# A change to a kernel

A Trainium2 kernel in raw Bass. Each change is traced through the code before it is run; then its result is given, and at the end why.

## The inputs

From the reference program:

~~~python
D_MODEL = 1024
BATCH = 1
SEQ = 1024
DEPTH = 1
HEAD_DIM = 64
Q_BLOCK = 128
EPS = 1e-6
A_HEADS = 8
A_W = A_HEADS * HEAD_DIM
B_HEADS = 8
B_W = B_HEADS * HEAD_DIM
B_Q_RANK = 256
B_KV_RANK = 128
IDX_HEADS = 8
IDX_DIM = 32
IDX_TOPK_MAX = 256
C_GROUPS = ((128, 1), (512, 4), (2048, 16))
C_HEADS_PER_GROUP = 4
C_HEADS = C_HEADS_PER_GROUP * len(C_GROUPS)
C_W = C_HEADS * HEAD_DIM
IN_WIDTHS = (A_W, A_W, A_W, A_HEADS, A_W,
             B_Q_RANK, B_KV_RANK, IDX_DIM, IDX_HEADS, B_W,
             C_W, C_W, C_W, C_W,
             D_MODEL, D_MODEL, D_MODEL)
D_IN = sum(IN_WIDTHS)
kernel_name = "hybrid_fox_dsa_dilated_gated"
F32 = jnp.float32
_drawn_inputs = setup_inputs
def setup_inputs(seed: int = 0) -> dict:
    key = jax.random.key(seed)
    ks = jax.random.split(key, 16)
    nrm = lambda k, shape, fan_in: jax.random.normal(k, shape, F32) * (fan_in ** -0.5)
    return {
        "x": jax.random.normal(ks[0], (BATCH, SEQ, D_MODEL), F32),
        "norm_g": 1.0 + 0.05 * jax.random.normal(ks[1], (DEPTH, D_MODEL), F32),
        "w_in": nrm(ks[2], (DEPTH, D_MODEL, D_IN), D_MODEL),
        "b_forget": 1.0 + 0.5 * jax.random.normal(ks[3], (DEPTH, A_HEADS), F32),
        "g_cq": 1.0 + 0.05 * jax.random.normal(ks[4], (DEPTH, B_Q_RANK), F32),
        "w_uq": nrm(ks[5], (DEPTH, B_Q_RANK, B_W), B_Q_RANK),
        "w_uq_idx": nrm(ks[6], (DEPTH, B_Q_RANK, IDX_HEADS * IDX_DIM), B_Q_RANK),
        "g_ckv": 1.0 + 0.05 * jax.random.normal(ks[7], (DEPTH, B_KV_RANK), F32),
        "w_ukv": nrm(ks[8], (DEPTH, B_KV_RANK, 2 * HEAD_DIM), B_KV_RANK),
        "w_a": nrm(ks[9], (DEPTH, A_W, D_MODEL), A_W),
        "w_b": nrm(ks[10], (DEPTH, B_W, D_MODEL), B_W),
        "w_c": nrm(ks[11], (DEPTH, C_W, D_MODEL), C_W),
        "w_o": nrm(ks[12], (DEPTH, D_MODEL, D_MODEL), D_MODEL),
        "final_g": 1.0 + 0.05 * jax.random.normal(ks[13], (D_MODEL,), F32),
    }
def setup_inputs(seed=0):
    import zlib
    import numpy as np
    out = dict(_drawn_inputs(seed))
    spreads = {}
    factors = {'g_ckv': 6.884}
    for name, (base, spread) in spreads.items():
        noise = np.random.default_rng([zlib.crc32(name.encode()), seed]).standard_normal(out[name].shape)
        drawn = base * np.exp(spread * noise) if base else spread * noise
        out[name] = __import__('jax').numpy.asarray(drawn.astype(out[name].dtype))
    for name, factor in factors.items():
        out[name] = (out[name] * factor).astype(out[name].dtype)
    return out
~~~

## The kernel

This version passes the check below. Parts that the changes do not touch are left out, as marked.

~~~python
from contextlib import ExitStack
import numpy as np
import concourse.bass as bass
from concourse import mybir
P = 128
D = 1024
T = 1024
KC = D // P
TB = T // P
HALF = 512
HD = 64
A_HEADS, B_HEADS, C_HEADS, IDX_HEADS = 8, 8, 12, 8
IDX_DIM = 32
# ... lines 14 to 17 left out
SCALE = HD ** -0.5
C_GROUPS = ((128, 1), (512, 4), (2048, 16))
# ... lines 20 to 23 left out
COL, at = {}, 0
# ... lines 25 to 29 left out
ALU = mybir.AluOpType
ACTF = mybir.ActivationFunctionType
# ... lines 32 to 42 stand in the diff
    plan, uses, blocks = [], [0] * 4, []
    count = {"ring": 0, "tp": 0, "hs": 0, "S": 0, "L": 0, "unit": 0, "z": 0, "zt": 0, "qk": 0}
    tiles, unit_of_tp, units_seen = {}, [], []
# ... lines 46 to 51 left out
    def nxt(name, n=1):
        count[name] += n
        return count[name] - n
    def step(kind, **kw):
        plan.append((kind, kw))
        return kw
# ... lines 58 to 65 left out
        for th in range(2):
# ... lines 67 to 70 left out
    def tile_pieces(kind, c, src, chunks=KC, **kw):
        u = [use(0), use(1)]
        tiles[kind, c] = u
        def read(th):
            name = kind[0] if kind[0] in "zgw" else kind
            if name == "z":
                share = ring()
                step("share", br=kw["br"], c=c, th=th, u=share)
                step("z", c=c, u=u, th=th, zn=nxt("z"), zt=nxt("zt"), share=share, **kw)
                if th:
                    split(kw["br"], c)
            elif kind == "ea":
                step("z_early", c=c, u=u, th=th, zt=nxt("zt"))
            else:
                if name in ("qa", "ka"):
                    kw["n"] = nxt("qk")
                step(name, c=c, u=u, th=th, **kw)
        for base in range(0, chunks, 4):
            nk = min(4, chunks - base)
            last = base + nk == chunks
            blocks.append(dict(kind=kind, nk=nk, c=c, base=base, last=last, done=u[1]))
            n = len(blocks) - 1
            for th in range(2):
                step("block", n=n, base=base, nk=nk, u=u[th], th=th, first=base == 0, last=last, src=src)
                if last:
                    later.append(lambda th=th: read(th))
                    if not defer[0]:
                        flush_later()
                yield
    def tile(*args, **kw):
        for _ in tile_pieces(*args, **kw):
            pass
    fill, owed = [], [0.0]
    def pump(pieces):
        owed[0] += pieces
        while owed[0] >= 1 and fill:
            owed[0] -= 1
            flush_later()
            try:
                next(fill[0])
            except StopIteration:
                fill.pop(0)
                owed[0] += 1
        if not fill:
            owed[0] = 0.0
# ... lines 116 to 120 left out
    picking += [(kind, i) for i in range(2, TB) for kind in ("ties", "mask")]
    def pick():
# ... lines 123 to 129 stand in the diff
            for f in before.get(s, []):
# ... lines 131 to 138 stand in the diff
                units[s - 2]["pv"] = ring()
# ... lines 140 to 146 stand in the diff
                    unit_of_tp.append(x)
# ... lines 148 to 160 stand in the diff
        units, before = [], {}
        for ch in range(NCH[br]):
# ... lines 163 to 167 left out
                    tiles["V" + br, ch, half] = ring()
# ... lines 169 to 171 left out
            before.setdefault(at + 1, []).append(v_turns)
            if br == "a":
                for i in range(4):
                    def bcast(h=2 * ch + i % 2, th=i // 2):
# ... lines 176 to 185 stand in the diff
    def share_turns(br):
        for half in range(2):
            step("share_turn", br=br, half=half, use=ring(), hs=nxt("hs"))
    def merge(br):
        n = NCH[br]
        early = EARLY if br == "a" else 0
        for c in range(early, n):
            for piece, _ in enumerate(tile_pieces("z" + br, c, "h", br=br)):
                for done in {0: (0,)}.get(piece, ()) if early and c == early else ():
                    shared(br, done)
# ... lines 196 to 208 stand in the diff
            step("x_turn", kc=kc, th=th, use=use(kc % 4), hs=nxt("hs"))
    step("phase", name="small")
# ... lines 211 to 213 left out
    for name, first, n in (("cq", 0, 2), ("ckv", 2, 1)):
# ... lines 215 to 225 left out
        step(kind, c=c, th=th, u=ring(), hs=nxt("hs"))
        low[kind, c] = count["hs"]
    for th in range(2):
# ... lines 229 to 244 left out
        for half in range(2):
# ... lines 246 to 259 left out
    while picking:
        pick()
    step("phase", name="a")
    attend("a", lambda: [tile_pieces("ea", c, "h") for c in range(EARLY)])
    step("phase", name="b")
# ... lines 265 to 271 stand in the diff
    pump(2)
    share_turns("b")
    flush()
    step("phase", name="o")
    first_wo = len(blocks)
    for half in range(2):
        for cc in range(KC):
            blocks.append(dict(kind="wo", nk=4, c=cc, half=half))
    step("final", first=first_wo, uses=list(uses), S=count["S"])
    return plan, blocks, dict(unit_of_tp=unit_of_tp, units=units_seen, tiles=tiles, first_wo=first_wo)
def hybrid_layer_kernel(nc, x, norm_g, w_in, b_forget, g_cq, w_uq, w_uq_idx, g_ckv, w_ukv, w_a, w_b, w_c, w_o, final_g,
                        out):
    plan, blocks, info = build_plan()
    tiles, units = info["tiles"], info["units"]
    with ExitStack() as ctx:
        def sb(name, shape, dt=F32, es=ctx):
# ... lines 288 to 292 left out
        hs = sb("hs", [P, 2, KC, T], F32R)
        w_raw = sb("w_raw", [P, RAW, 4, P])
        w_hl = sb("w_hl", [P, SPL, 2, 4, P], F32R)
        score = sb("score", [P, P * TB * (TB + 1) // 2])
# ... lines 297 to 299 left out
        tri_b = sb("tri_b", [P, P], BF16)
        c_tables = sb("c_tables", [P, 9 * HD])
        band, pairs = c_tables[:, 0:2 * P], c_tables[:, 2 * P:3 * P]
        stat = c_tables[:, 3 * P:9 * HD].rearrange("p (g b a h) -> p g b a h", g=3, b=TB, a=2)
# ... lines 304 to 307 left out
        den = wnat
        top8 = sb("top8", [P, 8])
        nmax = sb("nmax", [P, 8])
# ... lines 311 to 313 left out
        def at(kib, name, shape, dt=F32):
            with ExitStack() as es:
                if kib:
                    sb(name + "_below", [P, int(kib * 256)], F32, es)
                return sb(name, shape, dt, es)
# ... lines 319 to 331 left out
        Y = {"c": at(0, "yc", [P, 6, T]), "a": at(0, "ya", [P, 4, T]), "b": at(64, "yb", [P, 4, T])}
        Q = {"c": [at(k, f"qc{k}", [P, T]) for k in (24, 36)],
             "a": [at(k, f"qa{k}", [P, 2, T], F32R) for k in (80, 16)]}
        K = {"c": [at(k, f"kc{k}", [P, T]) for k in (28, 40)],
             "a": [at(k, f"ka{k}", [P, 2, T], F32R) for k in (88, 56)]}
# ... lines 337 to 343 stand in the diff
        bits, cand, keep, pos, val, thr, over, above, carry, need = (state[:, i, :] for i in range(10))
        pos, val, thr, over, need = (t.bitcast(F32) for t in (pos, val, thr, over, need))
        bmc = at(62, "bmc", [P, 2, 2 * P])
        negc = [at(k, f"negc{k}", [P, T]) for k in (44, 48, 52, 64)]
        khb, qb, srow = at(80, "khb", [P, 2, T], F32R), at(88, "qb", [P, 2, 2, HALF], F32R), at(76, "srow", [P, T])
# ... lines 349 to 351 left out
        shareC, selC = at(64, "shareC", [ROWS, T], F32R), at(68, "selC", [ROWS, C_HEADS, HD], F32R)
        YH = {"c": at(0, "ych", [P, 6, T], F32R), "a": at(0, "yah", [P, 4, T], F32R), "b": at(64, "ybh", [P, 4, T], F32R)}
        YL = {"c": at(24, "ycl", [P, 6, T], F32R), "a": at(16, "yal", [P, 4, T], F32R), "b": at(0, "ybl", [P, 4, T], F32R)}
# ... lines 355 to 364 stand in the diff
                  bank[2][:], bank[3][:], bank[0][:], bank[1][:]]
        qb_dram = nc.dram_tensor("qb_scratch", [B_HEADS // 2, 2, P, T], F32R, kind="Internal").ap()
        kb_dram = nc.dram_tensor("kb_scratch", [P, 2, T], F32R, kind="Internal").ap()
# ... lines 368 to 370 left out
        x_in = [sem(f"x_in{i}") for i in range(TB)]
# ... lines 372 to 376 left out
        bank_free = [sem(f"bank_free{i}") for i in range(4)]
        slot_full, slot_free, logit_ready = sem("slot_full"), sem("slot_free"), sem("logit_ready")
# ... lines 379 to 392 left out
        z_tanh, z_mul, mixed, early_done = sem("z_tanh"), sem("z_mul"), sem("mixed"), sem("early_done")
        kv_in, qb_in = sem("kv_in"), [sem(f"qb_in{i}") for i in range(2)]
        iq_in = [sem(f"iq_in{i}") for i in range(2)]
        m_high, m_low, o_full, o_free, res_ready = (sem(n) for n in ("m_high", "m_low", "o_full", "o_free", "res_ready"))
# ... lines 397 to 421 left out
        for n, b in enumerate(blocks):
# ... lines 423 to 428 left out
            elif kind == "small":
                src = [(0, cols(w_in[0], COL["fa"], 32)), (32, cols(w_in[0], COL["widx"], 32)),
                       (64, cols(w_in[0], COL["kidx"], 32)), (96, cols(w_in[0], COL["kidx"], 32))]
            elif kind in ("wa", "wb", "wc"):
                src = [(0, cols({"wa": w_a, "wb": w_b, "wc": w_c}[kind][0], c * P))]
            else:
                src = [(0, cols(w_in[0], COL["za" if kind == "ea" else kind] + (c if kind != "ckv" else 0) * P))]
            arrived[n % RAW] += 16 * len(src)
            loads.append((src, arrived[n % RAW]))
        def v_tokens(br, ch, t, b):
            g = ch // 2 if br == "c" else 0
            if g == 1:
                return t.rearrange("q (x r) -> q r x", r=4)[:, b // 2, (b % 2) * P:(b % 2 + 1) * P]
            return t[:, b * P:(b + 1) * P]
# ... lines 443 to 464 stand in the diff
        for kind, a in plan:
            steps.setdefault(kind, []).append(a)
        last_low = {"w" + br: max(z["hs"] for z in steps["z_split"] if z["br"] == br) + 1 for br in "cab"}
        split_of = {(z["br"], z["c"], z["th"]): z["hs"] for z in steps["z_split"]}
        mix_base = {"a": 0, "b": 2 * KC}
        b_low = max(r["hs"] for r in steps["rms_norm"]) + 2
        last_S, last_pv, last_logit = {}, {}, {}
# ... lines 472 to 478 stand in the diff
        shares = {"c": shareC, "a": rowsT, "b": rowsT}
# ... lines 480 to 484 left out
        def _(sp):
# ... lines 486 to 512 left out
            def then(ins):
                chain[0] += 1
                ins.then_inc(pool_consts, 1)
                pool.wait_ge(pool_consts, chain[0])
# ... lines 517 to 619 left out
        def _(pe):
            def split_product(out_, wh, wl, mh, ml, start, stop):
                pe.matmul(out_, wh, mh, start=start, stop=False)
                pe.matmul(out_, wh, ml, start=False, stop=False)
                return pe.matmul(out_, wl, mh, start=False, stop=stop)
            k = 0
            for kind, a in plan:
# ... lines 627 to 723 left out
                elif kind == "c_bcast":
# ... lines 725 to 727 left out
                    claim(pe, u)
# ... lines 729 to 735 stand in the diff
                                freed(pe, u)
# ... lines 737 to 739 left out
                    if last_slot(a) >= 2:
# ... lines 741 to 773 stand in the diff
                        claim(pe, grp["use"])
                        for j, (row, c) in enumerate(grp["parts"]):
# ... lines 776 to 778 left out
                elif kind == "pv":
                    for grp in a["groups"]:
                        freed(pe, grp["use"])
# ... lines 782 to 799 stand in the diff
                    if a["g"] == 0 and a["half"] == 0:
                        pe.wait_ge(slot_free, units_c[-1]["S"] + 1)
# ... lines 802 to 834 left out
                elif kind == "final":
                    pe.wait_ge(slot_free, a["S"])
                    for half in range(2):
# ... lines 838 to 841 left out
                        for cc, tb in order:
                            if half == 0 and tb == 0:
                                pe.wait_ge(m_low, cc + 1)
                                pe.wait_ge(w_low, a["first"] + cc + 1)
                            if half == 0 and cc == 0 and tb >= 4:
                                b = (2, 3, 0, 1)[tb - 4]
                                pe.wait_ge(bank_free[b], a["uses"][b])
                            if half == 1 and cc == 0:
                                pe.wait_ge(o_free, tb + 1)
# ... lines 851 to 858 stand in the diff
        @block.scalar
        def _(act):
# ... lines 861 to 863 left out
            def then(ins):
                chain[0] += 1
                ins.then_inc(act_chain, 1)
                act.wait_ge(act_chain, chain[0])
            def split_high(upto):
                while done[0] < min(upto, len(blocks)):
                    n = done[0]
                    b = blocks[n]
# ... lines 872 to 878 stand in the diff
                            block_done(act, n - SPL)
                        dst, src = w_hl[:, n % SPL, 0, 0:b["nk"], :], w_raw[:, n % RAW, 0:b["nk"], :]
                    A(dst, src, ACTF.Copy).then_inc(w_high, 1)
            k = counted = 0
            for kind, a in plan:
# ... lines 884 to 897 left out
                elif kind == "x_turn":
                    full(act, a["use"])
                    A(hs[:, 0, a["kc"], a["th"] * HALF:(a["th"] + 1) * HALF], bank[a["use"][0]][:], ACTF.Copy,
# ... lines 901 to 907 stand in the diff
                    dst = small[:] if kind == "small" else c_raw[a["c"]][:]
                    A(dst[:, th * HALF:(th + 1) * HALF], bank[th][:], ACTF.Copy).then_inc(bank_free[th], 1)
# ... lines 910 to 985 left out
                        full(act, tiles["V" + br, a["c"] - 1, 1])
# ... lines 987 to 1017 left out
                elif kind == "logits":
                    if a["br"] == "c" and a["b"] == 0:
                        g = a["ch"] // 2
                        if a["ch"]:
                            act.wait_ge(logit_ready, last_logit["c", a["ch"] - 1] + 1)
# ... lines 1023 to 1025 left out
                        for hh in range(2):
                            A(bmc[:, hh, 0:m.shape[1]], m, ACTF.Copy,
                              scale=float(np.float32(c_slope(2 * a["ch"] + hh)) * np.float32(C_GROUPS[g][1]))
                              ).then_inc(bias_ready, 1)
                elif kind == "exp":
# ... lines 1031 to 1039 stand in the diff
                    for grp in a["groups"]:
                        b = grp["use"][0]
                        n = len(grp["parts"])
                        full(act, grp["use"])
                        turned_room(act, grp)
# ... lines 1045 to 1059 stand in the diff
                        W = P * (j + 3)
                        A(idle_out[:, 0:W], score_of(j + 2), ACTF.Sign, bias=cand[:, j:j + 1].bitcast(F32), scale=-1.0,
                          accum_out=val[:, j:j + 1]).then_inc(act_counted, 1)
                        counted += 1
                        act.wait_ge(act_counted, counted)
                elif kind == "stat_turn":
                    full(act, a["use"])
                    g, half = a["g"], a["half"]
                    y, src = statT[:, g, :], bank[a["use"][0]][0:8, :]
# ... lines 1069 to 1095 left out
                elif kind == "z_early":
# ... lines 1097 to 1101 left out
                    A(tm_early[:, th, :], bank[th][:], ACTF.Tanh, scale=0.5).then_inc(z_tanh, 1)
                elif kind == "z_split":
                    th = a["th"]
                    act.wait_ge(z_mul, a["zn"] + 1)
                    A(YH[a["br"]][:, a["c"], th * HALF:(th + 1) * HALF], tm[:, 2 * th + 1, :], ACTF.Copy).then_inc(high_ready, 1)
                elif kind == "g":
                    br, c, th = a["br"], a["c"], a["th"]
                    full(act, a["u"][th])
                    if c < 2:
# ... lines 1111 to 1125 stand in the diff
                            A(hs[:, 0, cc, :], mT[:, cc, :], ACTF.Copy, scale=0.25).then_inc(m_high, 1)
                        split_high(a["first"] + cc + 1)
                    act.wait_ge(m_low, KC)
                    split_high(a["first"] + 2 * KC)
                    for b in range(TB):
                        act.wait_ge(res_ready, b + 1)
                        A(junk_o, xo[b], ACTF.Square, accum_out=ssq[:, b:b + 1]).then_inc(o_ssq, 1)
# ... lines 1133 to 1135 left out
        def _(dve):
# ... lines 1137 to 1139 left out
            def then(ins):
                chain[0] += 1
                ins.then_inc(dve_chain, 1)
                dve.wait_ge(dve_chain, chain[0])
            def split_low(upto):
                while done[0] < min(upto, len(blocks)):
                    n = done[0]
                    b = blocks[n]
# ... lines 1148 to 1154 stand in the diff
                        src = w_raw[:, n % RAW, 0:b["nk"], :]
                    v.tensor_tensor(lo, src, hi.bitcast(F32), ALU.subtract).then_inc(w_low, 1)
            def next_bit(n):
                if n == 0:
                    dve.wait_ge(pool_causal, PICKS)
                    for j in range(PICKS):
                        W = P * (j + 3)
# ... lines 1162 to 1189 left out
            def m_split_low(cc):
                dve.wait_ge(m_high, cc + 1)
                v.scalar_tensor_tensor(hs[:, 1, cc, :], mT[:, cc, :], 0.25, hs[:, 0, cc, :].bitcast(F32), ALU.mult,
                                       ALU.subtract).then_inc(m_low, 1)
            k = 0
            for kind, a in plan:
# ... lines 1196 to 1219 left out
                elif kind == "x_turn":
                    dve.wait_ge(high_ready, a["hs"] + 1)
                    ts = slice(a["th"] * HALF, (a["th"] + 1) * HALF)
                    b = a["use"][0]
                    v.scalar_tensor_tensor(hs[:, 1, a["kc"], ts], bank[b][:], gn[:, a["kc"]:a["kc"] + 1],
                                           hs[:, 0, a["kc"], ts].bitcast(F32), ALU.mult,
                                           ALU.subtract).then_inc(bank_free[b], 1)
                    if a["hs"] == 2 * KC - 1:
                        for x_turn in steps["x_turn"]:
                            freed(dve, x_turn["use"])
# ... lines 1230 to 1236 stand in the diff
                        full(dve, u)
                        v.tensor_scalar(c_tmp[:, 0, th * HALF:(th + 1) * HALF], bank[u[0]][:], 1.0 / width, EPS, ALU.mult,
                                        ALU.add).then_inc(rms_var, 1)
# ... lines 1240 to 1242 left out
                    for th, u in enumerate(a["u"]):
                        dve.wait_ge(rms_var, n0 + th + 1)
                        dve.sem_inc(bank_free[u[0]], 1)
# ... lines 1246 to 1301 left out
                elif kind == "i_dots":
                    W, i = (a["i"] + 1) * P, a["i"]
                    dve.wait_ge(slot_free, a["S"] + 1)
                    w = wnat[:, i, a["h"]:a["h"] + 1]
                    if a["h"] == 0:
                        v.tensor_scalar(score_of(i), relu_t[:, a["n"] % 2, 0:W], w, None, ALU.mult).then_inc(relu_used, 1)
                    else:
                        dve.wait_ge(relu_used, a["n"] - 5)
                        v.scalar_tensor_tensor(score_of(i), relu_t[:, a["n"] % 2, 0:W], w, score_of(i), ALU.mult,
                                               ALU.add).then_inc(relu_used, 1)
                    if a["h"] == IDX_HEADS - 1:
                        dve.wait_ge(relu_used, a["n"] + 1)
                        dve.sem_inc(score_done, 1)
# ... lines 1315 to 1331 stand in the diff
                    for j in range(PICKS):
                        if j not in BY_ACT:
# ... lines 1334 to 1422 left out
                elif kind == "z_shared":
# ... lines 1424 to 1430 left out
                    dve.sem_inc(bank_free[sh[0]], 1)
                elif kind == "z_split":
                    br, c, th = a["br"], a["c"], a["th"]
                    ts = slice(th * HALF, (th + 1) * HALF)
                    dve.wait_ge(high_ready, a["hs"] + 1)
                    low_of(YL[br][:, c, ts], tm[:, 2 * th + 1, :], YH[br][:, c, ts])
                elif kind == "w":
                    br, c, th = a["br"], a["c"], a["th"]
# ... lines 1439 to 1445 stand in the diff
                        v.scalar_tensor_tensor(so_far, gate, 1.0, bank[th][:], ALU.add, ALU.mult).then_inc(bank_free[th], 1)
                    else:
                        v.scalar_tensor_tensor(gate, gate, 1.0, bank[th][:], ALU.add, ALU.mult).then_inc(bank_free[th], 1)
                        freed(dve, a["u"][th])
# ... lines 1450 to 1457 stand in the diff
                            m_split_low(cc)
                        split_low(a["first"] + cc + 1)
                    split_low(a["first"] + 2 * KC)
                    dve.wait_ge(xo_in, 16 * TB)
                    for b in range(TB):
                        dve.wait_ge(o_full, b + 1)
                        v.tensor_tensor(xo[b][:, 0:HALF], banks8[b], xo[b][:, 0:HALF], ALU.add).then_inc(o_free, 1)
                    for b in range(TB):
                        dve.wait_ge(o_full, TB + b + 1)
                        v.tensor_tensor(xo[b][:, HALF:D], banks8[b], xo[b][:, HALF:D], ALU.add).then_inc(res_ready, 1)
                        dve.wait_ge(o_ssq, b + 1)
                        v.tensor_scalar(rstd[:, 0, b:b + 1], ssq[:, b:b + 1], 1.0 / D, EPS, ALU.mult,
                                        ALU.add).then_inc(o_var, 1)
# ... lines 1471 to 1478 left out
def kernel(**inputs):
# ... lines 1480 to 1485 left out
    for name in _INS:
        a = _np.ascontiguousarray(inputs[name])
        arrays[f"in_{name}_dram"] = a
        args.append(nc.dram_tensor(f"in_{name}_dram", a.shape, _mybir.dt.from_np(a.dtype), kind="ExternalInput").ap())
    for i, (shape, dtype) in enumerate(_OUTS):
        dt = _mybir.dt.from_np(_np.dtype(dtype))
        args.append(nc.dram_tensor(f"out_{i}_dram", shape, dt, kind="ExternalOutput").ap())
# ... lines 1493 to 1495 left out
~~~

## The check

Each version is built for the chip and then run in the instruction-level simulator with its race detector on. The run must end, and the outputs must be finite and agree with the reference within bounds. A version can fail by a data race, a semaphore race, a deadlock, NaN or inf, wrong values, a read of memory that it has not written, or a refusal by the build. The simulator fills memory that was never written with NaN and refuses most reads of bytes that still belong to an earlier tile.

## Change 1, to the kernel above

~~~diff
--- before.py
+++ after.py
@@ -32,11 +32,12 @@
 RAW = 3
 SPL = 3
 EARLY = 1
-RATE_B = 0.84
+RATE_B = 2.2
 PTS = 4
 LOW = 32
 ROWS = P
 NCH = {"a": 4, "b": 4, "c": 6}
+WIDE_UNITS = (((3, 0), (0, HALF)), ((2, 0), (1, HALF)), ((4, 0),), ((5, 0),), ((6, 0),), ((7, 0),))
 def c_slope(h):
     return float(np.float32(2.0 ** (-8.0 * (h + 1) / C_HEADS)))
 def build_plan():
@@ -123,7 +124,16 @@
         if picking:
             kind, n = picking.pop(0)
             step(kind, n=n)
-    def pair_run(units, before, rate):
+    def units_of(br, ch):
+        if br != "c":
+            sets = [[dict(b=b, at=at, W=P * (b + 1)) for b, at in unit] for unit in WIDE_UNITS]
+        elif ch // 2 == 2:
+            sets = [[dict(b=b, at=P * (b % 4), W=P) for b in range(b0, b0 + 4)] for b0 in (0, 4)]
+        else:
+            sets = [[dict(b=b, at=2 * P * (b % 2), W=P * min(b + 1, 2) if ch < 2 else P * (b % 2 + 1))
+                     for b in (b0, b0 + 1)] for b0 in range(0, TB, 2)]
+        return [dict(br=br, ch=ch, b=min(x["b"] for x in segs), segs=segs) for segs in sets]
+    def pair_run(units, before):
         n = len(units)
         defer[0] = True
         for s in range(n + 2):
@@ -131,8 +141,8 @@
                 f()
             if s < n:
                 x = units[s]
-                x["slots"] = 2 if x["W"] > HALF else 1
-                x.update(S=nxt("S", x["slots"]), L=nxt("L", 2), unit=nxt("unit"))
+                x["slots"] = 2 if max(y["at"] + y["W"] for y in x["segs"]) > HALF else 1
+                x.update(S=nxt("S", x["slots"]), L=nxt("L", 2 * len(x["segs"])), unit=nxt("unit"))
                 units_seen.append(x)
                 plan.append(("logits", x))
             if s >= 2:
@@ -140,7 +150,7 @@
                 plan.append(("pv", units[s - 2]))
             if 1 <= s <= n:
                 x = units[s - 1]
-                parts = [(hh, c) for hh in range(2) for c in range(x["W"] // P)]
+                parts = [(hh, y["at"] // P + c) for hh in range(2) for y in x["segs"] for c in range(y["W"] // P)]
                 x["groups"] = []
                 for g0 in range(0, len(parts), 4):
                     x["groups"].append(dict(use=ring(), tp=nxt("tp"), parts=parts[g0:g0 + 4]))
@@ -148,13 +158,16 @@
                 plan.append(("turn", x))
             if s < n:
                 plan.append(("exp", units[s]))
-                if units[s]["br"] == "c" and s % 2 == 1:
-                    pick()
+                if units[s]["br"] == "c":
+                    for _ in range(1 if units[s]["ch"] < 4 else 2):
+                        pick()
             x = units[min(s, n - 1)]
-            if x["br"] == "a" and x["ch"] == NCH["a"] - 1:
-                pump(1 if x["b"] >= 4 else 0)
+            if x["br"] == "a":
+                pump(2 if x["ch"] < NCH["a"] - 1 else 1 if x["b"] >= 4 else 0)
+            elif x["br"] == "c":
+                pump(6 if x["ch"] == NCH["c"] - 2 else 3)
             else:
-                pump(2 * rate)
+                pump(RATE_B)
             flush_later()
         defer[0] = False
     def attend(br, after):
@@ -176,10 +189,8 @@
                         tiles["negc", h, th] = ring()
                         step("c_bcast", h=h, th=th, u=tiles["negc", h, th])
                     before.setdefault(at - 5 + i if ch else 0, []).append(bcast)
-            for b in range(TB):
-                W = {0: P * min(b + 1, 2), 1: P * (b % 2 + 1), 2: P}[ch // 2] if br == "c" else P * (b + 1)
-                units.append(dict(br=br, ch=ch, b=b, W=W))
-        pair_run(units, before, 0.8)
+            units += units_of(br, ch)
+        pair_run(units, before)
         flush()
     def qkv(br, ch):
         return [tile_pieces(w + br, ch, "h") for w in "qkv"]
@@ -196,13 +207,13 @@
                 yield
         yield from tile_pieces("g" + br, 0, "h", br=br)
         for c in range(KC):
-            if c + 1 < KC:
-                yield from tile_pieces("g" + br, c + 1, "h", br=br)
-            if br == "b" and c == KC - 2:
-                step("m_split", chunks=range(4))
-            yield from tile_pieces("w" + br, c, "y", chunks=n, br=br, gate=tiles["g" + br, c])
-            if br == "b" and c == KC - 2:
-                step("m_split", chunks=range(4, KC - 2))
+            ahead = {KC - 3: (KC - 2, KC - 1), KC - 2: (), KC - 1: ()} if br == "b" else {KC - 1: ()}
+            for g in ahead.get(c, (c + 1,)):
+                yield from tile_pieces("g" + br, g, "h", br=br)
+            for th, _ in enumerate(tile_pieces("w" + br, c, "y", chunks=n, br=br, gate=tiles["g" + br, c])):
+                if br == "b" and c >= KC - 3:
+                    step("m_split", chunk=2 * (c - KC + 3) + th)
+                yield
     step("phase", name="x")
     for th in range(2):
         for kc in range(KC):
@@ -265,7 +276,7 @@
     share_turns("a")
     fill.append(merge("a"))
     pump(3)
-    pair_run([dict(br="b", ch=ch, b=b, W=(b + 1) * P) for ch in range(NCH["b"]) for b in range(TB)], {}, RATE_B)
+    pair_run([unit for ch in range(NCH["b"]) for unit in units_of("b", ch)], {})
     flush()
     step("phase", name="b_merge")
     fill.append(merge("b"))
@@ -337,7 +348,7 @@
         V = {"c": [at(k, f"vc{k}", [P, TB, P]) for k in (32, 44)], "a": [at(k, f"va{k}", [P, TB, P]) for k in (68, 24)],
              "b": at(96, "vb", [P, TB, HD])}
         VT = {"c": at(48, "vtc", [P, T]), "a": at(72, "vta", [P, T])}
-        PR = {"c": at(52, "pc", [P, 2, 2 * P]), "a": at(28, "pa", [P, 2, T]), "b": at(32, "pb", [P, 2, T])}
+        PR = {"c": at(64, "pc", [P, 2, HALF]), "a": at(28, "pa", [P, 2, T]), "b": at(32, "pb", [P, 2, T])}
         PT = {"c": at(54, "ptc", [P, 4, 4, P]), "a": at(36, "pta", [P, 4, 4, P]), "b": at(40, "ptb", [P, 4, 4, P])}
         idle_out, ties = at(96, "idle_out", [P, T], BF16), at(96, "ties", [P, T], F16)
         idle_out8, state = at(71, "idle_out8", [P, 6 * P], U8), at(71.75, "state", [P, 10, PICKS], I32)
@@ -355,10 +366,10 @@
         tm, tm_early = at(48, "tm", [P, 4, HALF]), at(72, "tm_early", [P, 2, HALF])
         ms = at(56, "ms", [P, 2, T])
         mT = at(16, "mT", [P, KC, T])
-        wo_hl = [at(64, "wo0", [P, 2, KC, HALF], F32R), at(16, "wo1", [P, 2, KC, HALF], F32R)]
+        wo_hl = [at(64, "wo0", [P, KC, 2, HALF], F32R), at(16, "wo1", [P, KC, 2, HALF], F32R)]
         xo_a, xo_b = at(48, "xo_a", [P, 4, D]), at(0, "xo_b", [P, 4, D])
         xo = [(xo_a if b < 4 else xo_b)[:, b % 4, :] for b in range(TB)]
-        fg, junk_o = score[:, 0:D], score[:, D:2 * D]
+        fg, junk_o, last_gate = score[:, 0:D], score[:, D:2 * D], score[:, 2 * D:3 * D]
         bank = [psum(f"bank{i}", HALF) for i in range(4)]
         slot = [psum(f"slot{i}", T) for i in range(2)]
         banks8 = [slot[0][:, 0:HALF], slot[0][:, HALF:T], slot[1][:, 0:HALF], slot[1][:, HALF:T],
@@ -443,22 +454,34 @@
         def score_of(i):
             o = P * i * (i + 1) // 2
             return score[:, o:o + P * (i + 1)]
-        def logit_bias(u, hh):
+        def wo_of(half, cc):
+            return wo_hl[half][:, (cc + KC // 2) % KC]
+        def gate_of(br, c, th):
+            if br == "b" and c == KC - 1:
+                return last_gate[:, th * HALF:(th + 1) * HALF]
+            return tm[:, 2 * (c % 2) + th, :]
+        def logit_bias(u, seg, hh):
             if u["br"] == "a":
-                return negc[(2 * u["ch"] + hh) % 4][:, 0:u["W"]]
+                return negc[(2 * u["ch"] + hh) % 4][:, 0:seg["W"]]
             if u["br"] == "b":
-                return score_of(u["b"])
-            return bmc[:, hh, 0:P] if u["ch"] // 2 == 2 else bmc[:, hh, 2 * P - u["W"]:2 * P]
-        def stats_of(u, hh):
+                return score_of(seg["b"])
+            return bmc[:, hh, 0:P] if u["ch"] // 2 == 2 else bmc[:, hh, 2 * P - seg["W"]:2 * P]
+        def logit_of(u, j, hh):
+            return u["L"] + hh * len(u["segs"]) + j
+        def stats_of(u, j, hh):
+            b = u["segs"][j]["b"]
             if u["br"] == "c":
                 h4 = 2 * (u["ch"] % 2) + hh
-                return stat[:, u["ch"] // 2, u["b"], 0, h4:h4 + 1], stat[:, u["ch"] // 2, u["b"], 1, h4:h4 + 1]
-            k, h = (u["L"] + hh) % 8, 2 * u["ch"] + hh
-            return nmax[:, k:k + 1], den[:, u["b"], h:h + 1]
-        def slot_of(u, hh):
+                return stat[:, u["ch"] // 2, b, 0, h4:h4 + 1], stat[:, u["ch"] // 2, b, 1, h4:h4 + 1]
+            k, h = logit_of(u, j, hh) % 8, 2 * u["ch"] + hh
+            return nmax[:, k:k + 1], den[:, b, h:h + 1]
+        def slot_of(u, seg, hh):
+            cols = slice(seg["at"], seg["at"] + seg["W"])
             if u["slots"] == 2:
-                return u["S"] + hh, slot[(u["S"] + hh) % 2][:, 0:u["W"]]
-            return u["S"], slot[u["S"] % 2][:, hh * HALF:hh * HALF + u["W"]]
+                return slot[(u["S"] + hh) % 2][:, cols]
+            return slot[u["S"] % 2][:, hh * HALF:(hh + 1) * HALF][:, cols]
+        def slot_number(u, hh):
+            return u["S"] + hh if u["slots"] == 2 else u["S"]
         def last_slot(u):
             return u["S"] + u["slots"] - 1
         steps = {}
@@ -472,7 +495,7 @@
         for u in units:
             last_S[u["br"], u["ch"]] = last_slot(u)
             last_pv[u["br"], u["ch"]] = u["pv"]
-            last_logit[u["br"], u["ch"]] = u["L"] + 1
+            last_logit[u["br"], u["ch"]] = logit_of(u, len(u["segs"]) - 1, 1)
         units_c = [u for u in units if u["br"] == "c"]
         stat_uses = [a["use"] for a in steps["stat_turn"]]
         share_uses = {br: [a["use"] for a in steps["share_turn"] if a["br"] == br] for br in "cab"}
@@ -729,7 +752,7 @@
                     pe.matmul(bank[u[0]][:], sel[:, a["h"], 0:1].to_broadcast([ROWS, P]), rowsT[:, th * HALF:(th + 1) * HALF],
                               start=True, stop=True).then_inc(bank_full[u[0]], 1)
                 elif kind == "logits":
-                    br, W = a["br"], a["W"]
+                    br = a["br"]
                     if br != "b" and a["b"] == 0:
                         for w in "qk":
                             for u in tiles[w + br, a["ch"]]:
@@ -741,33 +764,35 @@
                         pe.wait_ge(slot_free, last_slot(a) - 1)
                     if br == "c":
                         g, qt, kt = a["ch"] // 2, Q[br][a["ch"] % 2], K[br][a["ch"] % 2]
-                        for hh in range(2):
-                            rows = slice(HD * hh, HD * hh + HD)
-                            if g == 0:
-                                keys = kt[rows, (a["b"] + 1) * P - W:(a["b"] + 1) * P]
-                            elif g == 1:
-                                keys = kt[rows, :].rearrange("q (x r) -> q r x", r=4)[:, a["b"] // 2, 0:W]
-                            else:
-                                keys = v_tokens(br, a["ch"], kt[rows, :], a["b"])
-                            ins = pe.matmul(slot_of(a, hh)[1], v_tokens(br, a["ch"], qt[rows, :], a["b"]), keys,
-                                            start=True, stop=True)
+                        for seg in a["segs"]:
+                            b, W = seg["b"], seg["W"]
+                            for hh in range(2):
+                                rows = slice(HD * hh, HD * hh + HD)
+                                if g == 0:
+                                    keys = kt[rows, (b + 1) * P - W:(b + 1) * P]
+                                elif g == 1:
+                                    keys = kt[rows, :].rearrange("q (x r) -> q r x", r=4)[:, b // 2, 0:W]
+                                else:
+                                    keys = v_tokens(br, a["ch"], kt[rows, :], b)
+                                ins = pe.matmul(slot_of(a, seg, hh), v_tokens(br, a["ch"], qt[rows, :], b), keys,
+                                                start=True, stop=True)
                         ins.then_inc(slot_full, 1)
                     else:
-                        if br == "a":
-                            tq = slice(a["b"] * P, (a["b"] + 1) * P)
-                            qt, kt = Q["a"][a["ch"] % 2][:, :, tq], K["a"][a["ch"] % 2]
-                        else:
-                            tq = slice(a["b"] % 4 * P, (a["b"] % 4 + 1) * P)
-                            qt, kt = qb[:, a["b"] // 4, :, tq], khb
-                        for c0 in range(0, W, HALF):
-                            c1 = min(W, c0 + HALF)
-                            for n, (qp, kp) in enumerate(((0, 0), (0, 1), (1, 0))):
-                                for hh in range(2):
-                                    rows = slice(HD * hh, HD * hh + HD)
-                                    ins = pe.matmul(slot_of(a, hh)[1][:, c0:c1], qt[rows, qp, :], kt[rows, kp, c0:c1],
-                                                    start=n == 0, stop=n == 2)
-                                    if n == 2 and c1 == W and (hh or a["slots"] == 2):
-                                        ins.then_inc(slot_full, 1)
+                        for seg in a["segs"]:
+                            b, W = seg["b"], seg["W"]
+                            if br == "a":
+                                qt, kt = Q["a"][a["ch"] % 2][:, :, b * P:(b + 1) * P], K["a"][a["ch"] % 2]
+                            else:
+                                qt, kt = qb[:, b // 4, :, b % 4 * P:(b % 4 + 1) * P], khb
+                            for c0 in range(0, W, HALF):
+                                c1 = min(W, c0 + HALF)
+                                for n, (qp, kp) in enumerate(((0, 0), (0, 1), (1, 0))):
+                                    for hh in range(2):
+                                        rows = slice(HD * hh, HD * hh + HD)
+                                        ins = pe.matmul(slot_of(a, seg, hh)[:, c0:c1], qt[rows, qp, :], kt[rows, kp, c0:c1],
+                                                        start=n == 0, stop=n == 2)
+                                        if n == 2 and c1 == W and seg is a["segs"][-1] and (hh or a["slots"] == 2):
+                                            ins.then_inc(slot_full, 1)
                 elif kind == "turn":
                     pe.wait_ge(slot_free, last_slot(a) + 1)
                     for grp in a["groups"]:
@@ -782,18 +807,17 @@
                     if a["br"] != "b":
                         freed(pe, tiles["V" + a["br"], a["ch"], 1])
                     claim(pe, a["pv"])
-                    n = a["W"] // P
-                    first = a["b"] + 1 - n
-                    if a["br"] == "c" and a["ch"] // 2 == 1:
-                        first = a["b"] // 2 * 2
                     at_part = {part: (grp["tp"] % PTS, j) for grp in a["groups"] for j, part in enumerate(grp["parts"])}
-                    for c in range(n):
-                        for hh in range(2):
-                            t, j = at_part[hh, c]
-                            cols = slice(HD * hh, HD * hh + HD)
-                            values = V["b"][:, c, :] if a["br"] == "b" else V[a["br"]][a["ch"] % 2][:, first + c, cols]
-                            ins = pe.matmul(bank[a["pv"][0]][cols, 0:P], values, PT[a["br"]][:, t, j, :],
-                                            start=c == 0, stop=c == n - 1)
+                    for i, seg in enumerate(a["segs"]):
+                        n = seg["W"] // P
+                        first = seg["b"] // 2 * 2 if a["br"] == "c" and a["ch"] // 2 == 1 else seg["b"] + 1 - n
+                        for c in range(n):
+                            for hh in range(2):
+                                t, j = at_part[hh, seg["at"] // P + c]
+                                cols = slice(HD * hh, HD * hh + HD)
+                                values = V["b"][:, c, :] if a["br"] == "b" else V[a["br"]][a["ch"] % 2][:, first + c, cols]
+                                ins = pe.matmul(bank[a["pv"][0]][cols, i * P:(i + 1) * P], values, PT[a["br"]][:, t, j, :],
+                                                start=c == 0, stop=c == n - 1)
                     ins.then_inc(bank_full[a["pv"][0]], 1)
                 elif kind == "stat_turn":
                     claim(pe, a["use"])
@@ -851,8 +875,8 @@
                                 if tb == 0:
                                     pe.wait_ge(w_low, a["first"] + 2 * KC)
                             tk = slice(tb * P, (tb + 1) * P)
-                            w = wo_hl[half]
-                            ins = split_product(banks8[tb], hs[:, 0, cc, tk], hs[:, 1, cc, tk], w[:, 0, cc, :], w[:, 1, cc, :],
+                            w = wo_of(half, cc)
+                            ins = split_product(banks8[tb], hs[:, 0, cc, tk], hs[:, 1, cc, tk], w[:, 0, :], w[:, 1, :],
                                                 cc == 0, cc == KC - 1)
                             if cc == KC - 1:
                                 ins.then_inc(o_full, 1)
@@ -872,7 +896,7 @@
                     done[0] += 1
                     act.wait_ge(raw_in[n % RAW], loads[n][1])
                     if b["kind"] == "wo":
-                        dst = wo_hl[b["half"]][:, 0, b["c"], :]
+                        dst = wo_of(b["half"], b["c"])[:, 0, :]
                         src = w_raw[:, n % RAW].rearrange("p k c -> p (k c)")
                     else:
                         if n >= SPL:
@@ -901,7 +925,7 @@
                       scale=gn[:, a["kc"]:a["kc"] + 1]).then_inc(high_ready, 1)
                 elif kind == "block":
                     if a["th"] == 0:
-                        split_high(min(a["n"] + SPL, info["first_wo"]))
+                        split_high(min(a["n"] + SPL, info["first_wo"] + KC // 2))
                 elif kind in ("cq", "ckv", "small"):
                     th = a["th"]
                     full(act, a["u"][th])
@@ -1031,9 +1055,11 @@
                     if a["unit"]:
                         full(act, units[a["unit"] - 1]["groups"][-1]["use"])
                     for hh in range(2):
-                        act.wait_ge(logit_ready, a["L"] + hh + 1)
-                        mx, dn = stats_of(a, hh)
-                        ins = A(PR[a["br"]][:, hh, 0:a["W"]], slot_of(a, hh)[1], ACTF.Exp, bias=mx, scale=-1.0, accum_out=dn)
+                        for j, seg in enumerate(a["segs"]):
+                            act.wait_ge(logit_ready, logit_of(a, j, hh) + 1)
+                            mx, dn = stats_of(a, j, hh)
+                            ins = A(PR[a["br"]][:, hh, seg["at"]:seg["at"] + seg["W"]], slot_of(a, seg, hh), ACTF.Exp, bias=mx,
+                                    scale=-1.0, accum_out=dn)
                         if hh or a["slots"] == 2:
                             ins.then_inc(slot_free, 1)
                 elif kind == "turn":
@@ -1045,15 +1071,23 @@
                         A(PT[a["br"]][:, grp["tp"] % PTS, 0:n, :].rearrange("p c q -> p (c q)"), bank[b][:, 0:n * P],
                           ACTF.Copy).then_inc(bank_free[b], 1)
                 elif kind == "pv":
-                    br, ch, b = a["br"], a["ch"], a["b"]
+                    br, ch, segs = a["br"], a["ch"], a["segs"]
                     full(act, a["pv"])
-                    y, src = Y[br][:, ch, :], bank[a["pv"][0]][:, 0:P]
-                    if br == "c" and ch // 2 == 2:
-                        y = y.rearrange("q (u c) -> q c u", c=16)[:, 2 * b:2 * b + 2, :]
-                        src = src.rearrange("q (c u) -> q c u", c=2)
+                    y, src = Y[br][:, ch, :], bank[a["pv"][0]][:, 0:P * len(segs)]
+                    if br == "c":
+                        b, n = a["b"], len(segs)
+                        if ch // 2 == 2:
+                            y = y.rearrange("q (u c) -> q c u", c=16)[:, 2 * b:2 * (b + n), :]
+                            src = src.rearrange("q (c u) -> q c u", c=2 * n)
+                        elif ch // 2 == 1:
+                            y = y.rearrange("q (x r) -> q r x", r=4)[:, b // 2, :]
+                        else:
+                            y = y[:, b * P:(b + n) * P]
+                        ins = A(y, src, ACTF.Copy)
                     else:
-                        y = v_tokens(br, ch, y, b)
-                    A(y, src, ACTF.Copy).then_inc(bank_free[a["pv"][0]], 1)
+                        for i, seg in enumerate(segs):
+                            ins = A(y[:, seg["b"] * P:(seg["b"] + 1) * P], src[:, i * P:(i + 1) * P], ACTF.Copy)
+                    ins.then_inc(bank_free[a["pv"][0]], 1)
                 elif kind == "bit":
                     act.wait_ge(cand_ready, a["n"] + 1)
                     for j in BY_ACT:
@@ -1111,15 +1145,15 @@
                         act.wait_ge(low_ready, last_low["w" + br])
                     elif br == "c":
                         freed(act, tiles["w" + br, c - 2][th])
-                    else:
+                    elif br == "a" or c < KC - 1:
                         act.wait_ge(mixed, mix_base[br] + 2 * (c - 2) + th + 1)
-                    A(tm[:, 2 * (c % 2) + th, :], bank[th][:], ACTF.Tanh, scale=0.5).then_inc(bank_free[th], 1)
+                    A(gate_of(br, c, th), bank[th][:], ACTF.Tanh, scale=0.5).then_inc(bank_free[th], 1)
                 elif kind == "m_split":
+                    cc = a["chunk"]
                     for u in tiles["gb", KC - 1]:
                         full(act, u)
-                    for cc in a["chunks"]:
-                        act.wait_ge(mixed, mix_base["b"] + 2 * cc + 2)
-                        A(hs[:, 0, cc, :], mT[:, cc, :], ACTF.Copy, scale=0.25).then_inc(m_high, 1)
+                    act.wait_ge(mixed, mix_base["b"] + 2 * cc + 2)
+                    A(hs[:, 0, cc, :], mT[:, cc, :], ACTF.Copy, scale=0.25).then_inc(m_high, 1)
                 elif kind == "final":
                     for cc in range(KC):
                         if cc >= KC - 2:
@@ -1148,7 +1182,7 @@
                     done[0] += 1
                     dve.wait_ge(w_high, n + 1)
                     if b["kind"] == "wo":
-                        hi, lo = wo_hl[b["half"]][:, 0, b["c"], :], wo_hl[b["half"]][:, 1, b["c"], :]
+                        hi, lo = wo_of(b["half"], b["c"])[:, 0, :], wo_of(b["half"], b["c"])[:, 1, :]
                         src = w_raw[:, n % RAW].rearrange("p k c -> p (k c)")
                     else:
                         hi, lo = w_hl[:, n % SPL, 0, 0:b["nk"], :], w_hl[:, n % SPL, 1, 0:b["nk"], :]
@@ -1230,7 +1264,7 @@
                         dve.sem_inc(low_ready, 2 * KC)
                 elif kind == "block":
                     if a["th"] == 0:
-                        split_low(min(a["n"] + SPL, info["first_wo"]))
+                        split_low(min(a["n"] + SPL, info["first_wo"] + KC // 2))
                 elif kind == "rms_sum":
                     width = P * a["n"]
                     for th, u in enumerate(a["u"]):
@@ -1315,17 +1349,18 @@
                 elif kind == "logits":
                     for hh in range(2):
                         slope = 2.0 ** (-(2 * a["ch"] + hh + 1)) if a["br"] == "b" else 1.0
-                        s, o = slot_of(a, hh)
-                        dve.wait_ge(slot_full, s + 1)
+                        dve.wait_ge(slot_full, slot_number(a, hh) + 1)
                         if a["br"] == "a" and a["b"] in (0, 4):
                             freed(dve, tiles["negc", 2 * a["ch"] + hh, a["b"] // 4])
                         if a["br"] == "c" and a["b"] == 0:
                             dve.wait_ge(bias_ready, 2 * a["ch"] + hh + 1)
-                        if a["br"] == "a":
-                            diagonal = o[:, a["W"] - P:a["W"]]
-                            then(v.tensor_tensor(diagonal, diagonal, tri_b[:], ALU.add))
-                        v.tensor_tensor_reduce(o, o, logit_bias(a, hh), -slope, 0.0, ALU.add, ALU.min,
-                                               stats_of(a, hh)[0]).then_inc(logit_ready, 1)
+                        for j, seg in enumerate(a["segs"]):
+                            o = slot_of(a, seg, hh)
+                            if a["br"] == "a":
+                                diagonal = o[:, seg["W"] - P:seg["W"]]
+                                then(v.tensor_tensor(diagonal, diagonal, tri_b[:], ALU.add))
+                            v.tensor_tensor_reduce(o, o, logit_bias(a, seg, hh), -slope, 0.0, ALU.add, ALU.min,
+                                                   stats_of(a, j, hh)[0]).then_inc(logit_ready, 1)
                 elif kind == "bit":
                     next_bit(a["n"])
                     dve.wait_ge(cand_ready, a["n"] + 1)
@@ -1439,7 +1474,7 @@
                     ts = slice(th * HALF, (th + 1) * HALF)
                     full(dve, a["u"][th])
                     freed(dve, a["gate"][th])
-                    gate, so_far = tm[:, 2 * (c % 2) + th, :], ms[:, c % 2, ts]
+                    gate, so_far = gate_of(br, c, th), ms[:, c % 2, ts]
                     if br == "c":
                         if c >= 2:
                             dve.wait_ge(m_stored[c % 2], 16 * (c // 2))
@@ -1450,8 +1485,7 @@
                         dve.wait_ge(m_loaded[c % 2], 16 * ((KC // 2 if br == "b" else 0) + c // 2 + 1))
                         v.tensor_tensor(mT[:, c, ts] if br == "b" else so_far, so_far, gate, ALU.add).then_inc(mixed, 1)
                 elif kind == "m_split":
-                    for cc in a["chunks"]:
-                        m_split_low(cc)
+                    m_split_low(a["chunk"])
                 elif kind == "final":
                     for cc in range(KC):
                         if cc >= KC - 2:
~~~

### Trace

1. Hunks in order.
 - Constants: `RATE_B` 2.2; `WIDE_UNITS` packs key blocks of two query tiles.
 - `units_of`/`pair_run`: units carry `segs`; `S`, `L`, part columns, pick and pump counts change.
 - `merge`: gates `gb` 6 and 7 move before `wb` 5; `m_split` becomes one chunk per step.
 - `PR["c"]` moves from 52 to 64 KiB and doubles.
 - `wo_hl` is laid out per chunk; `wo_of` rotates by 4; `last_gate` lies in `score`.
 - `logit_bias`, `stats_of`, `slot_of`, `logit_of`: per segment; `slot_number`: per head.
 - PE logits and pv, ACT exp and pv, DVE logits: loops over segments.
 - `split_high`/`split_low` caps: `first_wo + KC // 2`. The ACT gate wait is dropped for `gb` 7.

2. Slot geometry. Wide units: (3 at 0, 0 at 512) reaches column 640; (2 at 0, 1 at 512) reaches 768; 4 to 7 reach 640 to 1024. All exceed `HALF`, so `slots` is 2 and head hh owns slot `(S+hh) % 2`. A matmul never crosses a bank: `c0` steps by 512 from `at` 0 or 512. Branch c, groups 0 and 1: even b at 0, width 128 or 256; odd b at 256, width 256. Group 2: four 128-wide segments. Each ends at or before 512, one bank per head. In bounds.

3. Can the accumulation flags of one segment damage another? In a/b logits the three products of a `c0` range finish before the next segment starts, and the two heads use different slots. The pv writes `cols` 0–63 or 64–127, columns `i * P`. Segment 1's `start` clears written-bits in the same bank and quadrants as segment 0, but segment 0 has all its products and only its data is read later. The Trainium skill's PSUM page says `first_mm` clears bits, not data. Closed.

4. `slot_full`: c increments once, on hh=1 of the last segment, and both DVE heads wait `slot_number` + 1 = S + 1. Wide units increment on `n == 2 and c1 == W and seg is a["segs"][-1]`, once per head: S+1, then S+2. Matmuls complete in program order by the TensorE page, so earlier segments are covered. `slot_free`: `ins` after the j loop, once per head for wide units, once for c. The PE logits wait is `last_slot(a) - 1`: for S=10, S+1=11, it waits 10, meaning every earlier slot is free.

5. `logit_ready`: `L` grows by 2 per segment. DVE walks hh outer, j inner; `logit_of` = L + hh·n + j. For n=4: hh=0 gives L..L+3, hh=1 gives L+4..L+7, and `last_logit` is L+7. In a/b, n is at most 2, so `nmax` needs four columns of 8 per unit. Unit s is written only after PE saw unit s-1's slots free, so reuse is ordered.

6. Parts and PT. Wide two-segment units: 5 chunks × 2 heads = 10 parts, 3 groups. Unit 7: 16 parts, 4 groups = `PTS`, the old maximum. Paired c units: 6 parts for the first group-0 pair (columns 0, 2, 3), else 6 or 8. `at_part[hh, seg["at"] // P + c]` uses the same keys as `parts`. The PR gap is never read.

7. PV evacuation. Group 2: `2 * b:2 * (b + n)` is 8 residues, `u` = 512/8 = 64 = T/16. Group 1: 256 columns match `[:, b // 2, :]` of length 256, with even then odd b. Group 0: contiguous 256. For a/b two copies go to separate tiles and the last carries the increment; ScalarE is FIFO.

8. First-unit tests on `a["b"]`: minima are 0, 1, 4, 5, 6, 7, so `in (0, 4)` fires before keys of that half are used; unit (2,1) needs only the first half. For c the minima include 0 exactly once per ch.

9. Turns of V at `at + 1`, first pv at `at + 2`: this holds even with two units per ch. For ch 4, `pump(6)` twice gives the 12 q/k/v pieces, v pieces after `v_turns` in the plan. Bcasts at `at-5..at-2` stay before `at` with six units. Picks: 16 + 8 = 24, as the old 48/2.

10. `PR["c"]` covers 64–68 KiB. `bmc` ends at 64, `VT` c at 52, `PT` c at 62. `shareC` and `negc64` start at 64. Could `shareC` be written while a turn still reads PR? The `stat_turn` matmul follows all turns in PE order, and ACT does `full(act, a["use"])` before filling `statT`, which comes before the shares. `negc64` serves head 3, much later. An early clear of `shareC`, if any, lies in left-out lines.

11. Gates. `gb` 7 goes to `score` floats 2048–3071 of 4608. The last score reader is DVE logits of b, already covered by ACT's `logit_ready` waits. `fg` and `junk_o` are disjoint. `gb` 6 overwrites `gb` 4's place after `mixed` for `wb` 4. DVE waits `freed(dve, a["gate"][th])` and uses the same `gate_of`. Dropping the `mixed` wait is sound, as that area is used once.

12. `m_split`: `wb` has one block, two pieces; c=5,6,7 give chunks 0..5; `final` does 6 and 7. ACT waits `full` on `gb` 7, the last reader of h, now planned before `wb` 5, and `mixed` for the chunk. Chunk 5 is taken at c=7, after `wb` 5. No forward wait.

13. Early wo splits. At block first_wo-1 the cap is first_wo+2, so only wo 0 and 1 are early. `wo_of(0, 0)` is index 4: 80–84 KiB; index 5: 84–88. `YH["b"]` is 64–80, `mT` 16–48, `tm` 48–56. `khb` at 80 is dead once the last b logits ran, which precede on ACT through exp.

14. wo 4 goes to 64–68, over `YH["b"]`. Does anything hold it until `wb` 7 is done? Its raw slot needs only wo 1's `w_low`, now early. The old layout put wo 0 there in `final` with an even weaker raw-slot dependency, so that dependency was never the guard. `step("phase", name="o")` stands before `final`, but its handler is left out. New early writes avoid 64–80, and every later one remains behind that phase. No printed line shows a guard weakened.

15. Readers of wo: PE uses `w[:, 0, :]`, `w[:, 1, :]` with the same `wo_of` and waits `w_low, a["first"] + cc + 1`. Half 1 is still written after `m_low` KC.

16. The counts, columns and waits agree. The riskiest accesses are PR c at 64 KiB, closed by `full(act, a["use"])` on the `stat_turn` except for an early clear of `shareC`, and wo 4 over `YH["b"]`, which rests on the unseen phase handler. The forecast is a pass, with residual doubt about the left-out lines.

Verdict before the run: it passes the check (chance of passing: 77 in 100).

### Result

The version failed with a data race.

~~~text
PsumBankConflict: PSUM bank conflict (core 0): Activation READ(slot0) and the earlier DVE WRITE(slot0) both use PSUM bank 4, partitions 0-31, and nothing orders them: the earlier instruction is DVE instruction #134 and engine Activation is only synchronized with DVE instructions through #133.
Prior Instruction I-12959 : DVE TENSOR_TENSOR_REDUCE_ADD_MIN out=[dt.float32@slot0_set+256:[[1024, 128], [1, 256]], dt.float32@c_tables_set+392:[[576, 128], [1, 1]]] in=[dt.float32@slot0_set+256:[[1024, 128], [1, 256]], dt.float32@bmc_set:[[512, 128], [1, 256]], 0, -1] isa_opcode=174 verify=True op_name=TENSOR_TENSOR_REDUCE_ADD_MIN rd1_en=True subdim=0 shape=CustomDveShape.TTSS imm2=0.0 row=1 perf_max=0 stateful=False 
Current Instruction I-10019 : ACT Activation wait:S[logit_ready]>=1 out=[dt.float32@pc_set:[[1024, 128], [1, 128]], dt.float32@c_tables_set+388:[[576, 128], [1, 1]]] in=[dt.float32@slot0_set:[[1024, 128], [1, 128]], dt.float32@c_tables_set+384:[[576, 128], [1, 1]], -1, 0] func=ActivationFunctionType.Exp 
~~~

## Trying a fix

The earlier instruction is DVE's reduce into slot0 columns 256 to 511, with its maximum at c_tables+392. The current one is the Exp of slot0 columns 0 to 127, waiting for logit_ready>=1. Both belong to head 0 of the first c unit: segment b=0 at 0, W=128, and segment b=1 at 256, W=256. logit_of gives 0 and 1, so act.wait_ge(logit_ready, logit_of(a, j, hh) + 1) asks only for 1 at j=0, while DVE may still write segment 1. The columns differ, but the 512 floats are one bank. Packing segments while waiting per segment set this off. The repair must hold a head's first Exp until its last reduce. The ACT wait suffices, keeping the packing; group 2's four segments need it too. Wide second segments start at 512, another bank.

~~~diff
--- before.py
+++ after.py
@@ -1056,6 +1056,6 @@
                         full(act, units[a["unit"] - 1]["groups"][-1]["use"])
                     for hh in range(2):
+                        act.wait_ge(logit_ready, logit_of(a, len(a["segs"]) - 1, hh) + 1)
                         for j, seg in enumerate(a["segs"]):
-                            act.wait_ge(logit_ready, logit_of(a, j, hh) + 1)
                             mx, dn = stats_of(a, j, hh)
                             ins = A(PR[a["br"]][:, hh, seg["at"]:seg["at"] + seg["W"]], slot_of(a, seg, hh), ACTF.Exp, bias=mx,
~~~

For the first unit the waits become 2 for head 0 and 4 for head 1; with four segments they are L+4 and L+8. Every reduce into a head's bank then precedes its exponentials, and the other head uses another bank. DVE reaches these counts without needing this unit's exponentials, so no circular wait arises. The remaining risk is a later fault hidden by this early stop, likely around pc at 64 KiB or the left-out phase and load handlers. Chance of passing: 76 in 100.

The patched version passed the check.

The pass confirms that one wait per head orders these accesses; the patched version was not run on a chip. It cures the fault and adds more order than needed: in wide units with two segments, segment 0's exponential now also waits for segment 1's reduce in another bank, an overlap given up. Limiting the longer wait to `slots` 1 would keep it. The try's "must" is too strong: holding each later reduce into the bank until the earlier segment's exponential has finished would also order the pair. The feared later fault did not appear.

## Why change 1 failed

The Trainium skill's PSUM page decides it: order two engines by bank × quadrant, not by address. It measured ScalarE–VectorE pairs on disjoint columns giving `PSUM_COLLISION` and mostly wrong data for colliding reads; a write colliding only with a read landed intact. This kernel on a chip: not run. Before the change, one reduction per head made `a["L"] + hh + 1` cover all of DVE's writes there.

The trace in hindsight. Step 5's counts hold, but it stopped short. It checked that `logit_of` matched DVE's order and ended at `nmax` reuse. It took a count that proves one segment's columns ready as enough to read its bank.

Step 2 had already written "one bank per head" for branch `c`, and step 3 asked about segments sharing a bank, but only for TensorE's accumulation flags. Setting ACT's read of segment 0 beside DVE's write of segment 1 would have shown the race from the printed `slot_of` and the exp loop alone.

Step 16's "The counts, columns and waits agree" is therefore false for branch `c`. The doubts it names, PR c at 64 KiB and wo 4, concern lines that the patched version keeps unchanged.

Step 1 is also wrong about gate `gb` 6, without bearing on this fault: the old loop already planned gate `c + 1` before `wb` `c`, so `gb` 6 stood before `wb` 5, and only `gb` 7 moves.

To carry over. When a change packs several separately signalled pieces into one PSUM bank, check that each access by another engine is ordered, before or after, against every access to that bank and quadrant, not just against the write of its own columns.
